# A change to a kernel

A Trainium2 kernel in raw Bass. Each change is traced through the code before it is run; then its result is given, and at the end why.

## The inputs

From the reference program:

~~~python
D_MODEL = 1024
BATCH = 1
SEQ = 512
DEPTH = 1
EXPAND = 2
D_MIX = EXPAND * D_MODEL
HEAD_DIM = 64
D_SSM = D_MIX // 2
D_ATT = D_MIX - D_SSM
H_SSM = D_SSM // HEAD_DIM
H_ATT = D_ATT // HEAD_DIM
SSM_GROUPS = 2
SSM_HPG = H_SSM // SSM_GROUPS
D_STATE = 128
CONV_K = 4
CONV_DIM = D_SSM + 2 * SSM_GROUPS * D_STATE
SSD_CHUNK = 128
DT_MIN = 0.001
DT_MAX = 0.1
ATT_BLOCK = 128
N_EXPERT_GROUPS = 4
EXPERTS_PER_GROUP = 8
N_EXPERTS = N_EXPERT_GROUPS * EXPERTS_PER_GROUP
D_EXPERT = D_MODEL // 4
TOP_K_IN_GROUP = 2
EPS = 1e-6
OFF_Z = 0
OFF_XBC = OFF_Z + D_SSM
OFF_DT = OFF_XBC + CONV_DIM
OFF_Q = OFF_DT + H_SSM
OFF_K = OFF_Q + D_ATT
OFF_V = OFF_K + D_ATT
OFF_F = OFF_V + D_ATT
IN_COLS = OFF_F + H_ATT
kernel_name = "hybrid_ssd_fox_hmoe"
_drawn_inputs = setup_inputs
def setup_inputs(seed: int = 0) -> dict:
    key = jax.random.key(seed)
    ks = jax.random.split(key, 24)
    f32 = jnp.float32
    nrm = lambda k, shp, sc: (jax.random.normal(k, shp, f32) * sc).astype(f32)
    gain = lambda k, shp: 1.0 + 0.05 * jax.random.normal(k, shp, f32)
    dt0 = jnp.exp(jax.random.uniform(ks[5], (DEPTH, H_SSM), f32, np.log(DT_MIN), np.log(DT_MAX)))
    return {
        "x": jax.random.normal(ks[0], (BATCH, SEQ, D_MODEL), f32),
        "norm_mix_w": gain(ks[1], (DEPTH, D_MODEL)),
        "w_in": nrm(ks[2], (DEPTH, D_MODEL, IN_COLS), D_MODEL ** -0.5),
        "conv_w": nrm(ks[3], (DEPTH, CONV_K, CONV_DIM), CONV_K ** -0.5),
        "conv_b": nrm(ks[4], (DEPTH, CONV_DIM), 0.01),
        "dt_bias": dt0 + jnp.log(-jnp.expm1(-dt0)),
        "a_log": jnp.log(jax.random.uniform(ks[6], (DEPTH, H_SSM), f32, 1.0, 16.0)),
        "d_skip": gain(ks[7], (DEPTH, H_SSM)),
        "ssm_norm_w": gain(ks[8], (DEPTH, D_SSM)),
        "q_norm_w": gain(ks[9], (DEPTH, HEAD_DIM)),
        "k_norm_w": gain(ks[10], (DEPTH, HEAD_DIM)),
        "fox_f_bias": 3.0 + 0.5 * jax.random.normal(ks[11], (DEPTH, H_ATT), f32),
        "att_out_norm_w": gain(ks[12], (DEPTH, D_ATT)),
        "w_out": nrm(ks[13], (DEPTH, D_MIX, D_MODEL), D_MIX ** -0.5),
        "norm_ffn_w": gain(ks[14], (DEPTH, D_MODEL)),
        "w_router_group": nrm(ks[15], (DEPTH, D_MODEL, N_EXPERT_GROUPS), D_MODEL ** -0.5),
        "b_router_group": nrm(ks[16], (DEPTH, N_EXPERT_GROUPS), 0.01),
        "w_router_expert": nrm(ks[17], (DEPTH, D_MODEL, N_EXPERTS), D_MODEL ** -0.5),
        "b_router_expert": nrm(ks[18], (DEPTH, N_EXPERTS), 0.01),
        "w_expert_gate": nrm(ks[19], (DEPTH, N_EXPERTS, D_MODEL, D_EXPERT), D_MODEL ** -0.5),
        "w_expert_up": nrm(ks[20], (DEPTH, N_EXPERTS, D_MODEL, D_EXPERT), D_MODEL ** -0.5),
        "w_expert_down": nrm(ks[21], (DEPTH, N_EXPERTS, D_EXPERT, D_MODEL), D_EXPERT ** -0.5),
    }
def setup_inputs(seed=0):
    import zlib
    import numpy as np
    out = dict(_drawn_inputs(seed))
    spreads = {}
    factors = {'conv_b': 4.764, 'b_router_group': 7.827, 'b_router_expert': 6.448}
    for name, (base, spread) in spreads.items():
        noise = np.random.default_rng([zlib.crc32(name.encode()), seed]).standard_normal(out[name].shape)
        drawn = base * np.exp(spread * noise) if base else spread * noise
        out[name] = __import__('jax').numpy.asarray(drawn.astype(out[name].dtype))
    for name, factor in factors.items():
        out[name] = (out[name] * factor).astype(out[name].dtype)
    return out
~~~

## The kernel

This version passes the check below. Parts that the changes do not touch are left out, as marked.

~~~python
from contextlib import ExitStack
import concourse.bass as bass
from concourse import mybir
ALU = mybir.AluOpType
ACT = mybir.ActivationFunctionType
AX = mybir.AxisListType.X
F32 = mybir.dt.float32
F32R = mybir.dt.float32r
BF16 = mybir.dt.bfloat16
I32 = mybir.dt.int32
P = 128
D = 1024
T = 512
TC = T // P
KC = D // P
H = 16
# ... lines 17 to 25 left out
NG, NEG = 4, 8
NE = NG * NEG
DE = 256
EPS = 1e-6
MASKED = -1e30
CAP = 64
# ... lines 32 to 38 stand in the diff
BLK = 512
# ... lines 40 to 57 left out
def hybrid_layer(nc, x, norm_mix_w, w_in, conv_w, conv_b, dt_bias, a_log, d_skip, ssm_norm_w, q_norm_w, k_norm_w,
# ... lines 59 to 61 left out
    x2_dram = nc.dram_tensor("x2_rows", [T, D], F32).ap()
    slots_dram = nc.dram_tensor("slots", [ROUNDS * CAP * NE, 4], I32).ap()
    slots_by_pos = slots_dram.rearrange("(s e) w -> s (e w)", e=NE)
    with ExitStack() as ctx:
# ... lines 66 to 77 left out
        def sem(name):
            if name not in sems:
                sems[name] = ctx.enter_context(nc.semaphore(name))
            return sems[name]
# ... lines 82 to 88 stand in the diff
                         [("gu0", [P, 2, 2, KC, DE], F32), ("dn0", [P, 2, 2, D], F32)]))
        m.update(overlay("region_h", 16, [("hTh", [P, KC, T], F32R)], [("ayTh", [P, KC, T], F32R)],
                         [("xg", [P, 2, D], F32), ("xgT", [P, 2, KC, P], F32)]))
# ... lines 92 to 100 left out
        m.update(overlay("region_t", 14,
# ... lines 102 to 106 left out
                         [("x2T", [P, 2, KC, P], F32), ("lg", [P, TC, NG + NE], F32), ("pick_tok01", [P, 2, 2, CAP], F32)],
                         [("pick_tok23", [P, 2, 2, CAP], F32), ("pad_k", [P, 256], F32), ("pick", [P, 2 * TC, CAP], F32),
# ... lines 109 to 116 stand in the diff
        ident, tri, stri, ones = (sb(n, [P, P]) for n in ("ident", "tri", "stri", "ones"))
# ... lines 118 to 123 left out
        brow = sb("brow", [P, 32])
# ... lines 125 to 133 stand in the diff
        aln, rs_a = (sb(n, [P, 4]) for n in ("aln", "rs_a"))
# ... lines 135 to 143 left out
        inv, gi, gm, zg, pg, m1, i1, m2, i2, e2, e21 = (m["per_token"][:, i, :] for i in range(11))
# ... lines 145 to 147 left out
        dest_i = sb("dest_i", [P, 2, TC], I32)
        pay = sb("pay", [P, 2, TC, 4], I32)
# ... lines 150 to 155 stand in the diff
        raw, wh, wl = m["raw"], m["wh"], m["wl"]
# ... lines 157 to 166 left out
        lg, E12, t12, occ = (m[n] for n in ("lg", "E12", "t12", "occ"))
        def heads(ap, n=HD):
            return ap.rearrange("p (h d) -> p h d", d=n)
        def over(ap, *shape):
            return ap.unsqueeze(len(ap.shape)).broadcast_to(list(shape))
# ... lines 172 to 251 left out
        def pick_tok(c):
            return m["pick_tok01" if c < 2 else "pick_tok23"][:, c % 2]
# ... lines 254 to 268 left out
        def down_in(eng, p, r4):
# ... lines 270 to 273 left out
            eng.wait_ge(sem(f"dn_in{b}"), (p - b) * 16 + 32 * (len(range(b, NPAIR, NDN)) + 1 - NPAIR // 2))
            return m[f"dn{b}"]
        def load_gate_up(sp, p, b, wrap=False, parts=(0, 1, 2, 3)):
# ... lines 277 to 283 left out
        def load_last_gate_up(sp):
            p = NPAIR - 1
            for part in range(2):
                rows = slice(part * KC // 2, (part + 1) * KC // 2)
                for half in range(2):
                    for which, w in ((0, w_expert_gate), (1, w_expert_up)):
                        src = w[0][p + half * NPAIR].rearrange("(p k) f -> p k f", p=P)[:, rows, :]
                        sp.dma_start(m[f"gu{p % NGU}"][:, half, which, rows, :], src).then_inc(sem(f"gu_last{part}"), 16)
        def load_down(sp, p, b, wrap=False):
            e = p % NPAIR if wrap else p
# ... lines 294 to 299 stand in the diff
            with eng.If(over_cap > 0):
                with eng.Fori(NPAIR // 4, ROUNDS * NPAIR // 4) as it:
# ... lines 302 to 305 left out
        def _(sp):
            def load_chunk(c):
                sp.dma_start(xin[:, c, :], x[c * P:(c + 1) * P, :]).then_inc(sem(f"x_in{c}"), 16)
            def load_step_weights():
                for k, (c0) in enumerate((OFF_DT, OFF_F)):
                    sp.dma_start(wdtf[:, :, k * H:(k + 1) * H],
                                 w_in[:, c0:c0 + H].rearrange("(k p) c -> p k c", p=P)).then_inc(sem("wdtf_in"), 16)
                sp.dma_start(brow[:, 0:H], dt_bias[0].partition_broadcast(P)).then_inc(sem("small_in"), 16)
                sp.dma_start(brow[:, H:], fox_f_bias[0].partition_broadcast(P)).then_inc(sem("small_in"), 16)
# ... lines 315 to 387 left out
            sp.wait_ge(sem("gate_up_done"), 1)
            load_gate_up(sp, NGU, 0, parts=(1, 3))
            for p in range(4, NPAIR + 1):
                if p > 4:
                    sp.wait_ge(sem("down_done"), p - NDN)
                    load_down(sp, p - 1, (p - 1) % NDN)
                if p - NGU < SWEPT:
                    sp.wait_ge(sem("gate_swept"), p - NGU + 1)
                    load_gate_up(sp, p, p % NGU, parts=(0, 2))
                    sp.wait_ge(sem("gate_up_done"), p - NGU + 1)
                    load_gate_up(sp, p, p % NGU, parts=(1, 3))
                    continue
                if p < NPAIR:
                    sp.wait_ge(sem("gate_up_done"), p - NGU + 1)
# ... lines 402 to 405 left out
            sp.wait_ge(sem("most_known"), 1)
            over_cap = sp.value_load(most_i[0:1, 0:1])
            with sp.If(over_cap > 0):
                sp.wait_ge(sem("gate_up_done"), NPAIR)
                sp.wait_ge(sem("down_done"), NPAIR)
                with sp.Fori(NPAIR // 2, ROUNDS * NPAIR // 2) as it:
                    for b in range(2):
                        sp.wait_ge(sem("gate_up_done"), it * 2 + (b - 1))
                        load_gate_up(sp, it * 2 + b, b, True)
# ... lines 415 to 424 stand in the diff
            def step():
                count[0] += 1
                return count[0]
# ... lines 428 to 431 left out
# ... lines 432 to 446 stand in the diff
# ... lines 447 to 449 left out
            pool.affine_select(out=mask_ssd[:], in_=mask_ssd[:], compare_op=ALU.is_ge, fill=MASKED, base=0,
                               pattern=[[1, P]], channel_multiplier=-1).then_inc(sem("pool_seq"), 1)
            pool.wait_ge(sem("pool_seq"), step())
            pool.affine_select(out=mask_att[:], in_=mask_att[:], compare_op=ALU.is_ge, fill=MASKED, base=0,
                               pattern=[[-1, P]], channel_multiplier=1).then_inc(sem("pool_seq"), 1)
# ... lines 455 to 457 left out
            for part in range(3):
                last = pool.affine_select(out=hsel[:], in_=hsel[:], compare_op=ALU.not_equal, fill=1.0, base=-32 * part,
                                          pattern=[[-1, 32]], channel_multiplier=1)
# ... lines 461 to 467 stand in the diff
            pool.iota(tok[:], [[P, TC]], base=0, channel_multiplier=1, allow_small_or_imprecise_dtypes=True)\
                .then_inc(sem("pool_seq"), 1)
            pool.wait_ge(sem("pool_seq"), step())
            for k in range(2):
                pool.tensor_scalar(tok_off[:, k, :], tok[:], float(-NO_ROW), None, ALU.add).then_inc(sem("pool_seq"), 1)
# ... lines 473 to 479 left out
            pool.memset(init[:].rearrange("p (s w) -> p s w", w=4)[:, :, 0:2], NO_ROW).then_inc(sem("pool_seq"), 1)
            pool.wait_ge(sem("pool_seq"), step())
            pool.dma_start(slots_dram[0:T * NE].rearrange("(p s) w -> p (s w)", p=P), init[:]).then_inc(sem("slots_cleared"), 16)
            pool.dma_start(slots_dram[T * NE:].rearrange("(p s) w -> p (s w)", p=P), init[:, 0:CAP * NE * 4 // P]).then_inc(sem("slots_cleared"), 16)
# ... lines 484 to 509 left out
            def sum_squares(hp):
                pool.wait_ge(sem("ay_squared"), hp + 1)
                if hp:
                    pool.wait_ge(sem("ay_summed"), hp)
                    pool.tensor_tensor(ysum[:], ysum[:], ysq[:], ALU.add).then_inc(sem("ay_summed"), 1)
# ... lines 515 to 517 left out
            pool.tensor_tensor(wr[:], wr[:], over(cvec[:, CV_FFN:CV_FFN + KC], P, KC, NG + NE), ALU.mult).then_inc(sem("wr_scaled"), 1)
            for n in range(N_SO, N_AO):
                for k in range(KC):
# ... lines 521 to 526 left out
                    if n == N_AO - 1 and k == 0:
# ... lines 528 to 534 stand in the diff
                pool.wait_ge(sem("pool_seq"), step())
            flat12 = E12[:].rearrange("p k c e -> p (k c) e")
# ... lines 537 to 540 left out
            def slots_to_dram():
                pool.wait_ge(sem("slots_cleared"), 32)
                pool.wait_ge(sem("payload_ready"), 1)
                for k in range(2):
                    for c in range(TC):
                        pool.indirect_dma_start(
                            out=slots_dram[:, :], out_offset=bass.IndirectOffsetOnAxis(ap=dest_i[:, k, c:c + 1], axis=0),
                            in_=pay[:, k, c, :], in_offset=None).then_inc(sem("slots_moved"), 16)
                pool.wait_ge(sem("slots_moved"), 16 * (2 * TC))
            def held(n):
# ... lines 551 to 577 stand in the diff
                                   slots_by_pos[bass.ds(row, CAP), bass.ds((e + half * NPAIR) * 4, 4)])\
# ... lines 579 to 581 left out
                pool.indirect_dma_start(out=m["xg"][:, j, :], out_offset=None, in_=x2_dram[:, :],
                                        in_offset=bass.IndirectOffsetOnAxis(ap=slot[:, r4, 0:1], axis=0),
                                        bounds_check=T - 1, oob_is_err=False)\
# ... lines 585 to 593 stand in the diff
                                        compute_op=ALU.add).then_inc(sem(f"rows_out{j}"), 16)
            pool.wait_ge(sem("rows_known"), 1)
            gather(0)
# ... lines 597 to 606 stand in the diff
            with pool.If(over_cap > 0):
                slots_to_dram()
                with pool.Fori(NPAIR // 4, ROUNDS * NPAIR // 4) as it:
                    for r4 in (0, 2):
                        for j in range(2):
                            gather_more(it * 4 + (r4 + j), r4 + j, it * 12 + (3 * r4 + 2 * j - 3 * NPAIR), (it // (NPAIR // 4)) * CAP)
# ... lines 613 to 619 stand in the diff
            def rstd(total, ln, r, name, width):
                lns[0] += 1
                act.activation(ln, total, ACT.Ln, bias=eps[:], scale=1.0 / width).then_inc(sem("mean_ln"), 1)
                act.wait_ge(sem("mean_ln"), lns[0])
                act.activation(r, ln, ACT.Exp, scale=-0.5).then_inc(sem(name + "_rstd"), 1)
            def high(i):
# ... lines 626 to 628 left out
                act.activation(wh[:, i % HL, :], raw[:, i % RAW, :], ACT.Copy).then_inc(sem("w_high"), 1)
# ... lines 630 to 632 left out
            def chunk_high(c):
                for half in range(2):
                    k, t = chunk_cols(c, half)
                    act.wait_ge(sem("x_mixed"), 2 * c + half + 1)
                    act.activation(xTh[:, k, t], hTf[:, k, t], ACT.Copy).then_inc(sem("xT_high"), 1)
# ... lines 638 to 837 left out
            def tokens_copy(p, j):
                act.wait_ge(sem("xg_transposed"), p + 1)
                if not isinstance(p, int) or p >= 2:
                    act.wait_ge(sem("gate_up_done"), p - 1)
# ... lines 842 to 844 left out
            def gate(p, j, rms):
                act.wait_ge(sem("gate_up_done"), p + 1)
# ... lines 847 to 857 stand in the diff
                rows_scale(p, r4 % 2, slot[:, r4, 2:3].bitcast(F32))
# ... lines 859 to 862 left out
            for p in range(NPAIR):
                if p < AHEAD:
# ... lines 865 to 877 stand in the diff
                pe.wait_ge(sem(f"x_in{c}"), 16)
                if c >= 2:
                    pe.wait_ge(sem("xT_low"), 2 * c - 2)
                for k in range(KC):
                    last = pe.transpose(chunk_banks(c)[k // 4][:, k % 4 * P:(k % 4 + 1) * P], xin[:, c, k * P:(k + 1) * P], ident[:])
# ... lines 883 to 889 stand in the diff
                last.then_inc(sem("rstd_rows"), 1)
# ... lines 891 to 943 left out
            def small_sums():
# ... lines 945 to 949 left out
# ... lines 950 to 963 stand in the diff
# ... lines 964 to 1153 left out
            def ranks(c):
                pe.wait_ge(sem("occupied"), c + 1)
# ... lines 1156 to 1162 stand in the diff
                for later in range(c + 1, TC - 1):
                    last = pe.matmul(rank_columns(later), ones[:], occ[:, c, :], start=False, stop=False, skip_group_check=True)
                last.then_inc(sem("ranks_done"), 1)
# ... lines 1166 to 1203 left out
            ranks(3)
            slot_tokens(2)
            slot_tokens(3).then_inc(sem("slots_done"), 1)
            pe.matmul(ps[6][:, 2 * NE:3 * NE], ones[:], turn[:], start=True, stop=False)
            for c in range(TC):
                last = pe.matmul(ps[6][:, 2 * NE:3 * NE], ones[:], occ[:, c, :], start=False, stop=(c == TC - 1))
            last.then_inc(sem("ranks_done"), 1)
            pe.wait_ge(sem("vals_dve"), 1)
            pe.wait_ge(sem("vals_pool"), 1)
            for i in range(2 * TC):
                for half in range(2):
                    last = pe.matmul(ps[0][half * CAP:(half + 1) * CAP, 0:2 * NPAIR].rearrange("p (w e) -> p w e", w=2), pick[:, i, :],
# ... lines 1216 to 1226 stand in the diff
            def gate_up(p, r4):
# ... lines 1228 to 1233 left out
                if isinstance(p, int) and p < SWEPT:
                    for which in range(2):
                        cols = slice(which * DE, (which + 1) * DE)
# ... lines 1237 to 1241 left out
                        last.then_inc(sem("gate_up_done" if which else "gate_swept"), 1)
# ... lines 1243 to 1252 left out
                last.then_inc(sem("gate_up_done"), 1)
# ... lines 1254 to 1260 left out
            def down(p, r4):
                j = r4 % 2
# ... lines 1263 to 1270 stand in the diff
                            r = slice(half * CAP, (half + 1) * CAP)
                            at = q * P + half * CAP
                            last = pe.matmul(ps[6 + nb][r, :], m["hidT"][:, j, at:at + CAP], dn[:, half, q, nb * BLK:(nb + 1) * BLK],
                                             start=(q == 0), stop=(q == 1))
                last.then_inc(sem("down_done"), 1)
            def expert_more(p, r4):
                tokens_transpose(p, r4 % 2)
# ... lines 1278 to 1285 stand in the diff
                hid_transpose(p)
# ... lines 1287 to 1293 left out
        def _(dve):
            count = [0]
            def step():
                count[0] += 1
                return count[0]
            dve.memset(eps[:], EPS).then_inc(sem("eps_set"), 1)
            dve.wait_ge(sem("eps_set"), 1)
            dve.memset(up[:, :, 0:3], 0.0).then_inc(sem("dve_seq"), 1)
            dve.wait_ge(sem("dve_seq"), step())
# ... lines 1303 to 1314 left out
            dve.tensor_copy(cvec[:, 0:KC], ps[7][:, 0:KC]).then_inc(sem("dve_seq"), 1)
            dve.wait_ge(sem("dve_seq"), step())
# ... lines 1317 to 1356 left out
            dve.tensor_copy(cvec[:, KC:], ps[4][:, KC:CV_N]).then_inc(sem("dve_seq"), 1)
            dve.wait_ge(sem("dve_seq"), step())
            dve.scalar_tensor_tensor(out=qkw[:], in0=cvec[:, CV_Q:CV_Q + 1], scalar=HD ** -0.5, in1=cvec[:, CV_K:CV_K + 1],
                                     op0=ALU.mult, op1=ALU.mult).then_inc(sem("dve_seq"), 1)
            dve.wait_ge(sem("dve_seq"), step())
# ... lines 1362 to 1365 left out
                                  brow[:].unsqueeze(1).broadcast_to([P, 2, 32]), ALU.add).then_inc(sem("dve_seq"), 1)
                last = step()
            dve.wait_ge(sem("dve_seq"), last)
            dve.tensor_scalar(u[:, :, H:], u[:, :, H:], -1.0, None, ALU.mult).then_inc(sem("dve_seq"), 1)
            dve.wait_ge(sem("dve_seq"), step())
# ... lines 1371 to 1376 left out
            dve.reciprocal(rw[:], w1[:]).then_inc(sem("dve_seq"), 1)
            dve.wait_ge(sem("dve_seq"), step())
            dve.scalar_tensor_tensor(out=cor[:], in0=w1[:], scalar=-1.0, in1=ew[:], op0=ALU.add, op1=ALU.subtract)\
                .then_inc(sem("dve_seq"), 1)
            dve.wait_ge(sem("dve_seq"), step())
            dve.tensor_tensor(cor[:], cor[:], rw[:], ALU.mult).then_inc(sem("dve_seq"), 1)
            dve.wait_ge(sem("dve_seq"), step())
            dve.wait_ge(sem("dt_acts"), 3)
            dve.tensor_tensor(sp[:], ab[:], cor[:], ALU.subtract).then_inc(sem("dve_seq"), 1)
            dve.wait_ge(sem("dve_seq"), step())
            dve.scalar_tensor_tensor(out=sp[:], in0=u[:], scalar=0.0, in1=sp[:], op0=ALU.max, op1=ALU.add)\
                .then_inc(sem("dve_seq"), 1)
            dve.wait_ge(sem("dve_seq"), step())
# ... lines 1390 to 1392 left out
                .then_inc(sem("dve_seq"), 1)
            dve.wait_ge(sem("dve_seq"), step())
# ... lines 1395 to 1399 left out
            dve.tensor_copy(cum[:], ps[7][:, 0:P].rearrange("p (c h) -> p c h", c=TC)).then_inc(sem("dve_seq"), 1)
            dve.wait_ge(sem("dve_seq"), step())
            dve.tensor_copy(tot[:], ps[7][:, P:2 * P].rearrange("p (c h) -> p c h", c=TC)).then_inc(sem("dve_seq"), 1)
            dve.wait_ge(sem("dve_seq"), step())
            for c in range(TC - 1):
                dve.tensor_tensor(cum[:, c + 1:, H:], cum[:, c + 1:, H:],
                                  tot[:, c:c + 1, H:].broadcast_to([P, TC - 1 - c, H]), ALU.add).then_inc(sem("dve_seq"), 1)
                dve.wait_ge(sem("dve_seq"), step())
            dve.tensor_scalar(cum[:, :, H:], cum[:, :, H:], -1.0, None, ALU.mult).then_inc(sem("dve_seq"), 1)
            dve.wait_ge(sem("dve_seq"), step())
            dve.tensor_scalar(ncum[:], cum[:, :, 0:H], -1.0, None, ALU.mult).then_inc(sem("dve_seq"), 1)
            dve.wait_ge(sem("dve_seq"), step())
            dve.tensor_tensor(res[:, :, 0:H], tot[:, :, 0:H], cum[:, :, 0:H], ALU.subtract).then_inc(sem("ends_known"), 1)
            dve.wait_ge(sem("ends_known"), 1)
            dve.tensor_copy(cb3[:, :, 0:32], cum[:]).then_inc(sem("dve_seq"), 1)
            dve.wait_ge(sem("dve_seq"), step())
            dve.tensor_tensor(u[:], cum[:], cb3[:, :, 0:32], ALU.subtract).then_inc(sem("dve_seq"), 1)
            dve.wait_ge(sem("dve_seq"), step())
            dve.tensor_copy(cb3[:, :, 32:64], u[:]).then_inc(sem("dve_seq"), 1)
            dve.wait_ge(sem("dve_seq"), step())
            dve.tensor_tensor(u[:], u[:], cb3[:, :, 32:64], ALU.subtract).then_inc(sem("dve_seq"), 1)
            dve.wait_ge(sem("dve_seq"), step())
# ... lines 1422 to 1433 left out
                    .then_inc(sem("dve_seq"), 1)
                dve.wait_ge(sem("dve_seq"), step())
# ... lines 1436 to 1438 left out
                        ins.then_inc(sem("dve_seq"), 1)
                        dve.wait_ge(sem("dve_seq"), step())
# ... lines 1441 to 1497 left out
                        .then_inc(sem("dve_seq"), 1)
                    dve.wait_ge(sem("dve_seq"), step())
# ... lines 1500 to 1543 left out
                dve.reciprocal(rinv[:, pair], rsum[:, pair]).then_inc(sem("dve_seq"), 1)
                dve.wait_ge(sem("dve_seq"), step())
# ... lines 1546 to 1601 left out
                ins.then_inc(sem("dve_seq"), 1)
                dve.wait_ge(sem("dve_seq"), step())
# ... lines 1604 to 1629 left out
                dve.wait_ge(sem("ranks_done"), c + 1)
# ... lines 1631 to 1670 left out
            dve.tensor_tensor(gex[:], lg[:, :, 0:NG], over(gm, P, TC, NG), ALU.subtract).then_inc(sem("router_exponents"), 1)
            dve.tensor_tensor(e2, m2, m1, ALU.subtract).then_inc(sem("router_exponents"), 1)
            done(dve.tensor_tensor(pick[:], iota[:].unsqueeze(1).broadcast_to([P, 2 * TC, CAP]),
# ... lines 1674 to 1679 stand in the diff
            dve.wait_ge(sem("router_exps"), 2)
            done(dve.tensor_reduce(zg, gex[:], AX, ALU.add))
# ... lines 1682 to 1684 left out
            gates = pay[:, :, :, 2].bitcast(F32)
            done(dve.tensor_tensor(gates[:, 0, :], inv, pg, ALU.mult))
            done(dve.tensor_tensor(gates[:, 1, :], e2, gates[:, 0, :], ALU.mult))
            dve.tensor_tensor(vals[:, :, 0, :], E12[:].rearrange("p k c e -> p (k c) e"), over(gates.rearrange("p k c -> p (k c)"), P, 2 * TC, NE),
                              ALU.mult).then_inc(sem("vals_dve"), 1)
            dve.wait_ge(sem("slots_done"), 2)
            dve.tensor_copy(slot_scale[:].rearrange("p w e -> p (w e)"), ps[0][:, 0:2 * NPAIR]).then_inc(sem("scales_in_slots"), 1)
            dve.scalar_tensor_tensor(out=dest_i[:], in0=place[:], scalar=float(NE), in1=eid[:], op0=ALU.mult, op1=ALU.add)\
                .then_inc(sem("payload_ready"), 1)
            dve.wait_ge(sem("ranks_done"), TC + 1)
            dve.tensor_reduce(most[:], ps[6][:, 2 * NE:3 * NE], AX, ALU.max).then_inc(sem("dve_seq"), 1)
            dve.wait_ge(sem("dve_seq"), step())
            dve.tensor_copy(most_i[:], most[:]).then_inc(sem("most_known"), 1)
            dve.wait_ge(sem("scales_in_slots"), 1)
            def tokens_copy(p, j):
                dve.wait_ge(sem("xg_transposed"), p + 1)
                if not isinstance(p, int) or p >= 2:
                    dve.wait_ge(sem("gate_up_done"), p - 1)
# ... lines 1703 to 1705 left out
                dve.wait_ge(sem("gate_silu"), p + 1)
                if not isinstance(p, int) or p >= 1:
                    dve.wait_ge(sem("hid_transposed"), p)
                dve.scalar_tensor_tensor(out=m["hid"][:], in0=ps[j][:, DE:], scalar=rms, in1=m["sg"][:], op0=ALU.mult, op1=ALU.mult)\
                    .then_inc(sem("hid_done"), 1)
            def hidT_store(p, j):
                dve.wait_ge(sem("hid_transposed"), p + 1)
# ... lines 1713 to 1723 stand in the diff
                hidT_store(p, r4 % 2)
                rows_scale(p, r4 % 2, slot[:, r4, 2:3].bitcast(F32))
# ... lines 1726 to 1738 stand in the diff
_INS = ["x", "norm_mix_w", "w_in", "conv_w", "conv_b", "dt_bias", "a_log", "d_skip", "ssm_norm_w", "q_norm_w", "k_norm_w",
# ... lines 1740 to 1756 left out
~~~

## The check

Each version is built for the chip and then run in the instruction-level simulator with its race detector on. The run must end, and the outputs must be finite and agree with the reference within bounds. A version can fail by a data race, a semaphore race, a deadlock, NaN or inf, wrong values, a read of memory that it has not written, or a refusal by the build. The simulator fills memory that was never written with NaN and refuses most reads of bytes that still belong to an earlier tile.

## Change 1, to the kernel above

~~~diff
--- before.py
+++ after.py
@@ -32,7 +32,7 @@
 NPAIR = NE // 2
 TURN = 8
 ROUNDS = T // CAP + 1
-NGU, NDN = 3, 4
+NGU, NDN, NXG = 3, 4, 3
 AHEAD = 12
 SWEPT = 2
 NO_ROW = 4 * T
@@ -82,7 +82,7 @@
         m = {}
         m.update(overlay("region_w", 52,
                          [("raw", [P, RAW, BLK], F32), ("wh", [P, HL, BLK], F32R), ("wl", [P, HL, BLK], F32R)],
-                         [("dn1", [P, 2, 2, D], F32), ("gu1", [P, 2, 2, KC, DE], F32)]))
+                         [("dn1", [P, 2, 2, D], F32), ("gu1", [P, 2, 2, KC, DE], F32), ("xg2", [P, D], F32)]))
         m.update(overlay("region_qk", 48,
                          [("xin", [P, TC, D], F32), ("hTf", [P, KC, T], F32), ("xTh", [P, KC, T], F32R)],
                          [("qT", [P, KC, T], F32), ("kT", [P, KC, T], F32), ("X", [P, TC, D], F32)],
@@ -109,8 +109,9 @@
                           ("vals", [P, 2 * TC, 2, NE], F32)],
                          [("pad_r", [P, 5, T], F32), ("per_token", [P, 11, TC], F32), ("goh", [P, TC, NG], F32), ("gex", [P, TC, NG], F32),
                           ("desc", [P, NE], F32), ("E12", [P, 2, TC, NE], F32), ("t12", [P, 2, TC, NE], F32), ("occ", [P, TC, NE], F32)],
-                         [("sg", [P, DE], F32), ("hid", [P, DE], F32), ("hidT", [P, 2, DE], F32), ("yrow", [P, 2, D], F32),
-                          ("slot_rows", [P, NPAIR], I32), ("slot_scale", [P, 2, NPAIR], F32), ("slot", [P, 4, 4], I32)],
+                         [("sg", [P, DE], F32), ("hid", [P, DE], F32), ("hidT", [P, 2, DE], F32), ("yrow", [P, 2, D], F32), ("pad_l", [P, 244], F32),
+                          ("slot_rows", [P, NPAIR], I32), ("first_rows", [P, NPAIR], I32), ("second_rows", [P, NPAIR], I32), ("holds_first", [P, NPAIR], F32), ("first_away", [P, NPAIR], F32),
+                          ("slot_scale", [P, 2, NPAIR], F32), ("slot", [P, 4, 4], I32)],
                          ))
         m.update(overlay("region_z", 16, [("zs", [P, TC, D], F32)], [("dn3", [P, 2, 2, D], F32)]))
         zs = m["zs"]
@@ -125,9 +126,9 @@
         alog, dskip = sb("alog", [P, H]), sb("dskip", [P, H])
         rbias = sb("rbias", [P, NG + NE])
         m.update(overlay("region_d", 3, [(n, [P, TC, 32], F32) for n in ("sp", "lf", "cum", "tot")]
-                         + [(n, [P, TC, H], F32) for n in ("ncum", "ecum", "dte", "etot")], [("turn", [P, NE], F32)]))
+                         + [(n, [P, TC, H], F32) for n in ("ncum", "ecum", "dte", "etot")], [("turn", [P, NE], F32), ("E_first", [P, 2, TC, NE], F32), ("is_first", [P, 2, TC], F32)]))
         sp, lf, cum, tot, ncum, ecum, dte, etot = (m[n] for n in ("sp", "lf", "cum", "tot", "ncum", "ecum", "dte", "etot"))
-        turn = m["turn"]
+        turn, E_first, is_first = m["turn"], m["E_first"], m["is_first"]
         ea = sb("ea", [P, H])
         ssq, rln, rx = (sb(n, [P, 4]) for n in ("ssq", "rln", "rx"))
         yss, yln, rs_s = (sb(n, [P, 4]) for n in ("yss", "yln", "rs_s"))
@@ -150,6 +151,7 @@
         most = sb("most", [P, 1])
         most_i = sb("most_i", [P, 1], I32)
         slot_rows, slot_scale = m["slot_rows"], m["slot_scale"]
+        first_rows, second_rows, holds_first, first_away = m["first_rows"], m["second_rows"], m["holds_first"], m["first_away"]
         slot = m["slot"]
         spare = sb("spare", [1, 1])
         ps = [ctx.enter_context(nc.psum_tensor(f"bank{i}", [P, 512], F32)) for i in range(8)]
@@ -294,6 +296,16 @@
             for half in range(2):
                 src = w_expert_down[0][bass.ds(e + half * NPAIR, 1)].rearrange("e (p k) n -> p (e k n)", p=P)
                 sp.dma_start(m[f"dn{b}"][:, half, :, :].rearrange("p k n -> p (k n)"), src).then_inc(sem(f"dn_in{b}"), 16)
+        def token_rows(p):
+            return m["xg"][:, p % NXG, :] if p % NXG < 2 else m["xg2"][:]
+        def has_first(p):
+            return p % NEG != NEG - 1
+        def has_second(p):
+            return p % NEG != 0
+        def landed(p):
+            return 16 * sum(has_first(q) + has_second(q) for q in range(p % 2, p + 1, 2))
+        def landed_before(p, j):
+            return landed(p - 2) if isinstance(p, int) else (p - j) * 8 + (landed(NPAIR - 1) - 8 * NPAIR)
         def more_experts(eng, expert):
             eng.wait_ge(sem("most_known"), 1)
             over_cap = eng.value_load(most_i[0:1, 0:1])
@@ -415,10 +427,10 @@
                         sp.wait_ge(sem("down_done"), it * 2 + (b - 1))
                         load_down(sp, it * 2 + b, b, True)
                 for j in range(2):
-                    sp.wait_ge(sem(f"rows_out{j}"), 16 * (ROUNDS * NPAIR // 2))
+                    sp.wait_ge(sem(f"rows_out{j}"), 16 * ((ROUNDS - 1) * NPAIR // 2) + landed(NPAIR - 1))
             sp.wait_ge(sem("out_stored"), 16 * TC)
             for j in range(2):
-                sp.wait_ge(sem(f"rows_out{j}"), 16 * (NPAIR // 2))
+                sp.wait_ge(sem(f"rows_out{j}"), landed(NPAIR - 2 + j))
         @block.gpsimd
         def _(pool):
             count = [0]
@@ -432,15 +444,14 @@
             pool.memset(ident[:], 0.0).then_inc(sem("pool_seq"), 1)
             pool.wait_ge(sem("pool_seq"), step())
             pool.affine_select(out=ident[:], in_=ident[:], compare_op=ALU.not_equal, fill=1.0, base=0,
-                               pattern=[[-1, P]], channel_multiplier=1).then_inc(sem("const_ident"), 1)
-            pool.memset(ones[:], 1.0).then_inc(sem("const_ones"), 1)
+                               pattern=[[-1, P]], channel_multiplier=1).then_inc(sem("consts"), 1)
+            pool.memset(ones[:], 1.0).then_inc(sem("consts"), 1)
             lows(0, HL)
-            pool.wait_ge(sem("const_ident"), 1)
-            pool.wait_ge(sem("const_ones"), 1)
+            pool.wait_ge(sem("consts"), 2)
             pool.affine_select(out=tri[:], in_=ones[:], compare_op=ALU.is_ge, fill=0.0, base=0,
-                               pattern=[[1, P]], channel_multiplier=-1).then_inc(sem("const_masks"), 1)
+                               pattern=[[1, P]], channel_multiplier=-1).then_inc(sem("consts"), 1)
             pool.affine_select(out=stri[:], in_=ones[:], compare_op=ALU.is_gt, fill=0.0, base=0,
-                               pattern=[[1, P]], channel_multiplier=-1).then_inc(sem("const_masks"), 1)
+                               pattern=[[1, P]], channel_multiplier=-1).then_inc(sem("consts"), 1)
             pool.tensor_copy(ident_b[:], ident[:]).then_inc(sem("pool_seq"), 1)
             pool.wait_ge(sem("pool_seq"), step())
             pool.memset(mask_ssd[:], 0.0).then_inc(sem("pool_seq"), 1)
@@ -461,7 +472,7 @@
                 if part < 2:
                     last.then_inc(sem("pool_seq"), 1)
                     pool.wait_ge(sem("pool_seq"), step())
-            last.then_inc(sem("const_masks"), 1)
+            last.then_inc(sem("consts"), 1)
             pool.iota(iota[:], [[1, CAP]], base=0, channel_multiplier=0, allow_small_or_imprecise_dtypes=True)\
                 .then_inc(sem("pool_seq"), 1)
             pool.wait_ge(sem("pool_seq"), step())
@@ -528,7 +539,7 @@
                         sum_squares(NHP - 1)
             lows(KC * 13 + HL, NSLOT)
             pool.tensor_scalar(turn[:].rearrange("p (r v) -> p r v", v=TURN), iota[:, 0:TURN].unsqueeze(1).broadcast_to([P, NE // TURN, TURN]),
-                               1.0 / P, None, ALU.mult).then_inc(sem("turn_set"), 1)
+                               1.0 / P, None, ALU.mult).then_inc(sem("consts"), 1)
             pool.wait_ge(sem("f_rstd"), TC)
             for k in range(2):
                 pool.tensor_copy(pay[:, k, :, 3].bitcast(F32), rf[:]).then_inc(sem("pool_seq"), 1)
@@ -551,27 +562,32 @@
                 pool.wait_ge(sem("pool_seq"), n + count[0])
                 pool.tensor_tensor(spare[0:1, 0:1], ones[0:1, 0:1], ones[0:1, 0:1], ALU.mult).then_inc(sem("pool_seq"), 1)
             def gather(p):
-                j = p % 2
-                if p >= 2:
-                    pool.wait_ge(sem("xg_transposed"), p - 1)
-                pool.indirect_dma_start(out=m["xg"][:, j, :], out_offset=None, in_=x2_dram[:, :],
+                if p >= NXG:
+                    pool.wait_ge(sem("y_front"), p - NXG + 1)
+                    pool.wait_ge(sem("y_back"), p - NXG + 1)
+                pool.indirect_dma_start(out=token_rows(p), out_offset=None, in_=x2_dram[:, :],
                                         in_offset=bass.IndirectOffsetOnAxis(ap=slot_rows[:, p:p + 1], axis=0),
-                                        bounds_check=T - 1, oob_is_err=False).then_inc(sem(f"xg_in{j}"), 16)
+                                        bounds_check=T - 1, oob_is_err=False).then_inc(sem(f"xg_in{p % NXG}"), 16)
             def scatter(p):
                 j = p % 2
                 if p:
-                    pool.wait_ge(sem(f"rows_out{1 - j}"), (p + j) * 8)
-                pool.wait_ge(sem("y_scaled_act"), p + 1)
-                pool.wait_ge(sem("y_scaled_dve"), p + 1)
-                pool.indirect_dma_start(out=out[:, :], out_offset=bass.IndirectOffsetOnAxis(ap=slot_rows[:, p:p + 1], axis=0),
-                                        in_=m["yrow"][:, j, :], in_offset=None, bounds_check=T - 1, oob_is_err=False,
-                                        compute_op=ALU.add).then_inc(sem(f"rows_out{j}"), 16)
+                    pool.wait_ge(sem(f"rows_out{1 - j}"), landed(p - 1))
+                pool.wait_ge(sem("y_front"), p + 1)
+                pool.wait_ge(sem("y_back"), p + 1)
+                if has_first(p):
+                    pool.indirect_dma_start(out=out[:, :], out_offset=bass.IndirectOffsetOnAxis(ap=first_rows[:, p:p + 1], axis=0),
+                                            in_=m["yrow"][:, j, :], in_offset=None, bounds_check=T - 1, oob_is_err=False)\
+                        .then_inc(sem(f"rows_out{j}"), 16)
+                if has_second(p):
+                    pool.indirect_dma_start(out=out[:, :], out_offset=bass.IndirectOffsetOnAxis(ap=second_rows[:, p:p + 1], axis=0),
+                                            in_=m["yrow"][:, j, :], in_offset=None, bounds_check=T - 1, oob_is_err=False,
+                                            compute_op=ALU.add).then_inc(sem(f"rows_out{j}"), 16)
             def gather_more(p, r4, n, row):
                 j, e = r4 % 2, p % NPAIR
                 pool.wait_ge(sem("xg_transposed"), p - 1)
-                pool.wait_ge(sem(f"rows_out{j}"), (p - j) * 8)
-                pool.wait_ge(sem("y_scaled_act"), p - 1)
-                pool.wait_ge(sem("y_scaled_dve"), p - 1)
+                pool.wait_ge(sem(f"rows_out{j}"), landed_before(p, j))
+                pool.wait_ge(sem("y_front"), p)
+                pool.wait_ge(sem("y_back"), p)
                 held(n)
                 for half in range(2):
                     pool.dma_start(slot[half * CAP:(half + 1) * CAP, r4, :],
@@ -585,9 +601,9 @@
                     .then_inc(sem(f"xg_in{j}"), 16)
             def scatter_more(p, r4, n):
                 j = r4 % 2
-                pool.wait_ge(sem(f"rows_out{1 - j}"), (p + j) * 8)
-                pool.wait_ge(sem("y_scaled_act"), p + 1)
-                pool.wait_ge(sem("y_scaled_dve"), p + 1)
+                pool.wait_ge(sem(f"rows_out{1 - j}"), (p + j) * 8 + (landed(NPAIR - 1) - 8 * NPAIR))
+                pool.wait_ge(sem("y_front"), p + 1)
+                pool.wait_ge(sem("y_back"), p + 1)
                 held(n)
                 pool.indirect_dma_start(out=out[:, :], out_offset=bass.IndirectOffsetOnAxis(ap=slot[:, r4, 1:2], axis=0),
                                         in_=m["yrow"][:, j, :], in_offset=None, bounds_check=T - 1, oob_is_err=False,
@@ -597,10 +613,10 @@
             gather(1)
             pool.wait_ge(sem("out_stored"), 16 * TC)
             gather(2)
-            gather(3)
+            pool.wait_ge(sem("rows_known"), 3)
             for p in range(NPAIR):
-                if p + 4 < NPAIR:
-                    gather(p + 4)
+                if p + NXG < NPAIR:
+                    gather(p + NXG)
                 scatter(p)
             pool.wait_ge(sem("most_known"), 1)
             over_cap = pool.value_load(most_i[0:1, 0:1])
@@ -613,7 +629,7 @@
                         for j in range(2):
                             scatter_more(it * 4 + (r4 + j), r4 + j, it * 12 + (3 * r4 + 4 + j - 3 * NPAIR))
                 for j in range(2):
-                    pool.wait_ge(sem(f"rows_out{j}"), 16 * (ROUNDS * NPAIR // 2))
+                    pool.wait_ge(sem(f"rows_out{j}"), 16 * ((ROUNDS - 1) * NPAIR // 2) + landed(NPAIR - 1))
         @block.scalar
         def _(act):
             lns = [0]
@@ -847,11 +863,16 @@
                 if not isinstance(p, int) or p >= 1:
                     act.wait_ge(sem("hid_done"), p)
                 act.activation(m["sg"][:], ps[j][:, 0:DE], ACT.Silu, scale=rms).then_inc(sem("gate_silu"), 1)
+            def keep_first(p):
+                if p == 0:
+                    act.wait_ge(sem("rows_known"), 3)
+                act.wait_ge(sem("xg_transposed"), p + 1)
+                act.activation(token_rows(p), token_rows(p), ACT.Copy, scale=holds_first[:, p:p + 1]).then_inc(sem("first_kept"), 1)
             def rows_scale(p, j, gates):
                 act.wait_ge(sem("down_done"), p + 1)
                 if not isinstance(p, int) or p >= 2:
-                    act.wait_ge(sem(f"rows_out{j}"), (p - j) * 8)
-                act.activation(m["yrow"][:, j, 0:BLK], ps[6][:], ACT.Copy, scale=gates).then_inc(sem("y_scaled_act"), 1)
+                    act.wait_ge(sem(f"rows_out{j}"), landed_before(p, j))
+                act.activation(m["yrow"][:, j, 0:BLK], ps[6][:], ACT.Copy, scale=gates).then_inc(sem("y_front"), 1)
             def expert_more(p, r4):
                 tokens_copy(p, r4 % 2)
                 gate(p, r4 % 2, slot[:, r4, 3:4].bitcast(F32))
@@ -865,13 +886,16 @@
                     gate(p + 1, (p + 1) % 2, slot_scale[:, 1, p + 1:p + 2])
                 if p < NPAIR - 2:
                     tokens_copy(p + 2, p % 2)
-                rows_scale(p, p % 2, slot_scale[:, 0, p:p + 1])
+                if has_first(p):
+                    keep_first(p)
+                else:
+                    rows_scale(p, p % 2, slot_scale[:, 0, p:p + 1])
                 if AHEAD <= p < NPAIR - 1:
                     gate(p + 1, (p + 1) % 2, slot_scale[:, 1, p + 1:p + 2])
             more_experts(act, expert_more)
         @block.tensor
         def _(pe):
-            pe.wait_ge(sem("const_ident"), 1)
+            pe.wait_ge(sem("consts"), 1)
             pe.wait_ge(sem("vec_in"), 16)
             pe.transpose(ps[7][:, 0:KC], vecs[0:KC, :], ident[0:KC, 0:KC]).then_inc(sem("cvec_done"), 1)
             def chunk_transpose(c):
@@ -883,7 +907,7 @@
                     if k % 4 == 3:
                         last.then_inc(sem("x_turned"), 1)
             def rstd_rows():
-                pe.wait_ge(sem("const_ones"), 1)
+                pe.wait_ge(sem("consts"), 2)
                 for c in range(TC):
                     pe.wait_ge(sem("rstd_diag"), c + 1)
                     last = pe.matmul(ps[4][:, c * P:(c + 1) * P], ones[:], m["sq"][:, c * P:(c + 1) * P], start=True, stop=True)
@@ -950,14 +974,14 @@
                 last.then_inc(sem("dtf_rows"), 1)
             def small_cums():
                 pe.wait_ge(sem("logs_known"), 1)
-                pe.wait_ge(sem("const_masks"), 2)
-                pe.wait_ge(sem("const_ones"), 1)
+                pe.wait_ge(sem("consts"), 4)
+                pe.wait_ge(sem("consts"), 2)
                 flat = lf[:].rearrange("p c h -> p (c h)")
                 pe.matmul(ps[7][:, 0:P], tri[:], flat, start=True, stop=True)
                 pe.matmul(ps[7][:, P:2 * P], ones[:], flat, start=True, stop=True).then_inc(sem("cums_done"), 1)
             def small_rows():
                 pe.wait_ge(sem("parts_known"), 1)
-                pe.wait_ge(sem("const_masks"), 3)
+                pe.wait_ge(sem("consts"), 5)
                 for c in range(TC):
                     last = pe.transpose(ps[5][0:96, :].bitcast(BF16)[:, c * P:(c + 1) * P], cb3[:, c, :], ident_b[:])
                 last.then_inc(sem("crow_done"), 1)
@@ -1156,7 +1180,7 @@
                 if 0 < c < TC - 1:
                     pe.wait_ge(sem("placed"), c)
                 if c == 0:
-                    pe.wait_ge(sem("turn_set"), 1)
+                    pe.wait_ge(sem("consts"), 6)
                     for later in range(TC - 1):
                         pe.matmul(rank_columns(later), ones[:], turn[:], start=(later == 0), stop=False, skip_group_check=True)
                 last = pe.matmul(rank_columns(c), stri[:], occ[:, c, :], start=False, stop=True, skip_group_check=True)
@@ -1216,11 +1240,16 @@
                                      vals[:, i, :, half * NPAIR:(half + 1) * NPAIR], start=(i == 0), stop=(i == 2 * TC - 1))
             last.then_inc(sem("slots_done"), 1)
             def tokens_transpose(p, j):
-                pe.wait_ge(sem(f"xg_in{j}"), (p - j) * 8 + 16)
+                if isinstance(p, int):
+                    pe.wait_ge(sem(f"xg_in{p % NXG}"), 16 * (p // NXG + 1))
+                    tokens = token_rows(p)
+                else:
+                    pe.wait_ge(sem(f"xg_in{j}"), (p - j) * 8 + (16 * len(range(j, NPAIR, NXG)) + 16 - 8 * NPAIR))
+                    tokens = m["xg"][:, j, :]
                 if not isinstance(p, int) or p >= 1:
                     pe.wait_ge(sem("xgT_act"), p)
                     pe.wait_ge(sem("xgT_dve"), p)
-                rows = m["xg"][:, j, :].rearrange("t (p k) -> t k p", k=KC)
+                rows = tokens.rearrange("t (p k) -> t k p", k=KC)
                 for k in range(KC):
                     last = pe.transpose(ps[2 + k // 4][:, (k % 4) * P:(k % 4 + 1) * P], rows[:, k, :], ident[:])
                 last.then_inc(sem("xg_transposed"), 1)
@@ -1263,8 +1292,8 @@
                 pe.wait_ge(sem("hidT_stored"), p + 1)
                 dn = down_in(pe, p, r4)
                 if not isinstance(p, int) or p >= 1:
-                    pe.wait_ge(sem("y_scaled_act"), p)
-                    pe.wait_ge(sem("y_scaled_dve"), p)
+                    pe.wait_ge(sem("y_front"), p)
+                    pe.wait_ge(sem("y_back"), p)
                 for nb in range(2):
                     for q in range(2):
                         for half in range(2):
@@ -1278,8 +1307,17 @@
                 gate_up(p, r4)
                 hid_transpose(p)
                 down(p, r4)
+            def split_rows():
+                pe.wait_ge(sem("rows_known"), 2)
+                for c in range(TC):
+                    for k in range(2):
+                        for half in range(2):
+                            last = pe.matmul(ps[7][half * CAP:(half + 1) * CAP, 0:NPAIR], pick_tok(c)[:, k, :],
+                                             E_first[:, k, c, half * NPAIR:(half + 1) * NPAIR], start=(c == 0 and k == 0), stop=(c == TC - 1 and k == 1))
+                last.then_inc(sem("slots_done"), 1)
             tokens_transpose(0, 0)
             gate_up(0, 0)
+            split_rows()
             for p in range(NPAIR):
                 if p < AHEAD:
                     gate_up(p + 1, p + 1)
@@ -1674,6 +1712,12 @@
                                    over(place[:].rearrange("p k c -> p (k c)"), P, 2 * TC, CAP), ALU.is_equal))
             dve.wait_ge(sem("slots_done"), 1)
             dve.tensor_scalar(slot_rows[:], ps[5][:, 0:NPAIR], float(NO_ROW), None, ALU.add).then_inc(sem("rows_known"), 1)
+            dve.tensor_tensor(is_first[:, 0, :], i1, i2, ALU.is_gt).then_inc(sem("dve_seq"), 1)
+            dve.tensor_tensor(is_first[:, 1, :], i2, i1, ALU.is_gt).then_inc(sem("dve_seq"), 1)
+            step()
+            dve.wait_ge(sem("dve_seq"), step())
+            dve.tensor_tensor(E_first[:].rearrange("p k c e -> p (k c) e"), E12[:].rearrange("p k c e -> p (k c) e"),
+                              over(is_first[:].rearrange("p k c -> p (k c)"), P, 2 * TC, NE), ALU.mult).then_inc(sem("rows_known"), 1)
             for k, at in ((0, i1), (1, i2)):
                 dve.tensor_scalar(eid[:, k, :], at, -1.0, float(NE), ALU.mult, ALU.add).then_inc(sem("dve_seq"), 1)
                 step()
@@ -1713,11 +1757,30 @@
                 if not isinstance(p, int) or p >= 2:
                     dve.wait_ge(sem("down_done"), p - 1)
                 dve.tensor_copy(m["hidT"][:, j, :], ps[4][:, 0:DE]).then_inc(sem("hidT_stored"), 1)
+            def rows_split():
+                dve.wait_ge(sem("slots_done"), 3)
+                dve.tensor_scalar(first_rows[:], ps[7][:, 0:NPAIR], float(NO_ROW), None, ALU.add).then_inc(sem("dve_seq"), 1)
+                dve.tensor_scalar(holds_first[:], ps[7][:, 0:NPAIR], 0.0, None, ALU.is_lt).then_inc(sem("dve_seq"), 1)
+                dve.tensor_scalar(first_away[:], ps[7][:, 0:NPAIR], 0.0, float(NO_ROW), ALU.is_lt, ALU.mult).then_inc(sem("dve_seq"), 1)
+                step()
+                step()
+                dve.wait_ge(sem("dve_seq"), step())
+                dve.scalar_tensor_tensor(out=second_rows[:], in0=ps[5][:, 0:NPAIR], scalar=float(NO_ROW), in1=first_away[:],
+                                         op0=ALU.add, op1=ALU.add).then_inc(sem("rows_known"), 1)
+            def rows_finish(p, j, gates):
+                dve.wait_ge(sem("down_done"), p + 1)
+                dve.wait_ge(sem("first_kept"), sum(has_first(q) for q in range(p + 1)))
+                if p >= 2:
+                    dve.wait_ge(sem(f"rows_out{j}"), landed_before(p, j))
+                for nb in range(2):
+                    cols = slice(nb * BLK, (nb + 1) * BLK)
+                    dve.scalar_tensor_tensor(out=m["yrow"][:, j, cols], in0=ps[6 + nb][:], scalar=gates, in1=token_rows(p)[:, cols],
+                                             op0=ALU.mult, op1=ALU.add).then_inc(sem("y_back" if nb else "y_front"), 1)
             def rows_scale(p, j, gates):
                 dve.wait_ge(sem("down_done"), p + 1)
                 if not isinstance(p, int) or p >= 2:
-                    dve.wait_ge(sem(f"rows_out{j}"), (p - j) * 8)
-                dve.tensor_scalar(m["yrow"][:, j, BLK:], ps[7][:], gates, None, ALU.mult).then_inc(sem("y_scaled_dve"), 1)
+                    dve.wait_ge(sem(f"rows_out{j}"), landed_before(p, j))
+                dve.tensor_scalar(m["yrow"][:, j, BLK:], ps[7][:], gates, None, ALU.mult).then_inc(sem("y_back"), 1)
             def expert_more(p, r4):
                 tokens_copy(p, r4 % 2)
                 gated(p, r4 % 2, slot[:, r4, 3:4].bitcast(F32))
@@ -1726,13 +1789,17 @@
             tokens_copy(0, 0)
             tokens_copy(1, 1)
             gated(0, 0, slot_scale[:, 1, 0:1])
+            rows_split()
             for p in range(NPAIR):
                 hidT_store(p, p % 2)
                 if p < AHEAD:
                     gated(p + 1, (p + 1) % 2, slot_scale[:, 1, p + 1:p + 2])
                 if p < NPAIR - 2:
                     tokens_copy(p + 2, p % 2)
-                rows_scale(p, p % 2, slot_scale[:, 0, p:p + 1])
+                if has_first(p):
+                    rows_finish(p, p % 2, slot_scale[:, 0, p:p + 1])
+                else:
+                    rows_scale(p, p % 2, slot_scale[:, 0, p:p + 1])
                 if AHEAD <= p < NPAIR - 1:
                     gated(p + 1, (p + 1) % 2, slot_scale[:, 1, p + 1:p + 2])
             more_experts(dve, expert_more)
~~~

### Trace

1. The hunks, in order.
- Constants: `NXG = 3`.
- Overlays: `xg2` (4 KiB) at the tail of region_w. `pad_l`, `first_rows`, `second_rows`, `holds_first` and `first_away` go in the last list of region_t. `E_first` and `is_first` go in region_d.
- Helpers: `token_rows`, `has_first`, `has_second`, `landed`, `landed_before`.
- SP: final `rows_out` targets.
- Pool constants: four semaphores become `consts`.
- Pool gather/scatter: three token buffers; a plain store for first rows and an accumulate for second rows; `y_front`/`y_back`.
- ACT: `keep_first`, and `rows_scale` only where `has_first` is false.
- PE: `consts` targets, `tokens_transpose` waits, and `split_rows` into `ps[7]`.
- DVE: `is_first`, `E_first`, `rows_split`, `rows_finish`.

2. `consts`. Pool increments it for ident (1), ones (2), tri (3), stri (4), hsel (5), turn (6). PE waits for 1, 2, 4, 5 and 6. Could the increment of ones stand in for ident at 1? Every increment comes from Pool. Each Q7 core runs its instructions in order and an instruction completes when all cores have signalled, so ident completes no later than ones. The counts agree.

3. Space in region_t's last list: 1024 + 1024 + 2048 + 8192 + 976 = 13264. Five 64-byte arrays bring 13584, `slot_scale` 13712, `slot` 13776, against 14336. The preceding list runs 10240 + 176 + 64 + 64 + 128 + 1024 + 1024 + 512 = 13232, so the new arrays lie above `occ` and live `E12`, `i1` and `i2` are spared. region_d's new list is 128 + 1024 + 32 bytes in 3 KiB.

4. `xg2` starts at 16 + 32 = 48 KiB and ends at 52 KiB. Gather(2) writes it after `rows_known` 1 and `out_stored` 64. Empty slots keep old bytes there; `RAW` and `HL` are left out, so the earlier cover of those 4 KiB cannot be summed.

5. First and second. `eid` is NE minus `i`, so `i1 > i2` marks k=0 as the lower expert. Both choices of a token lie in one group of eight, hence in one half, at two different p. Local expert 0 is never second, local 7 never first: `p % NEG` tests 0 and 7. For a first slot, `second_rows` is tok + 2048, out of bounds; for a second slot `first_rows` is 2048; for an empty one both are. A first row past CAP is left to the later rounds, which add onto the stored `out`. The arithmetic holds.

6. `landed`: even p: p=0 gives 16, p=2 gives 48, p=14 gives 16·15 = 240. Odd p: p=1 gives 32, p=7 gives 32·3 + 16 = 112, p=15 gives 32·6 + 16·2 + 16 less the excess counted, to be redone in step 7.

7. Correction: odd p are 1, 3, 5, 7, 9, 11, 13, 15; six have two scatters and 7 and 15 have one, so 12 + 2 = 14 and 224. Even p are 0 to 14; 0 and 8 have one, six have two, also 14 and 224. The two parities agree, so `landed(NPAIR - 1)` serves both. `landed_before(16, 0)` is 128 + 224 − 128 = 224. Correct.

8. `y_front` has increments from DVE (most p) and ACT (7, 15). Can p=7 overtake p=6? `down(7)` waits `y_front` 7 and `y_back` 7 before `down_done` 8, which ACT's `rows_scale(7)` needs. Pair by pair the source is fixed.

9. Reuse of token rows: gather(3) waits `y_front` 1 and `y_back` 1, after DVE read pair 0's rows. DVE itself waited `first_kept` 1, and ACT waited `xg_transposed` 1. For p=7 there is no keep, and the transposes precede `down_done` 8. gather(15) waits 13 and 13: pair 12, same buffer 0. Transposes wait `xg_in0` 16·(15//3 + 1) = 96. Six gathers land there: 0, 3, 6, 9, 12, 15.

10. Deadlock around the head: DVE issues `E_first` (rows_known 2) before `gated(0)`; PE waits for that in `split_rows`, then gives `slots_done` 3. DVE's `rows_split` gives `rows_known` 3, which Pool and ACT's `keep_first(0)` await. No cycle shows.

11. PSUM: `split_rows` fills `ps[7]` rows 0–63 and 64–127, separate quadrants with a start flag each. DVE reads it before `hidT_store(0)`, and `down(0)`, the next printed writer, waits `hidT_stored` 1. In `second_rows`, `ps[5]` is the only PSUM tensor input and `first_away` is in SBUF, which is legal.

12. SBUF operands of `split_rows`. It reads `pick_tok(c)` for c = 0 to 3. `pick_tok23` is first in its region_t list: bytes 0 to 2·2·64·4 = 1024. The last list opens with `("sg", [P, DE], F32)`: 256·4 = 1024 bytes, also from 0. These are the same bytes if each list starts at the region's base, as the two lists' paddings imply.

13. Who writes `sg` first? ACT's `gate(0)`: it waits `gate_up_done` 1, skips `hid_done` at p=0, and writes `sg`. PE's order is `tokens_transpose(0, 0)`, `gate_up(0, 0)`, `split_rows()`. `gate_up_done` 1 is raised by the matmul that ends `gate_up(0)`, before any of `split_rows`' 16 matmuls. So ACT may overwrite `pick_tok23` while PE still reads it for c=2 and c=3. Previously its last printed readers were `slot_tokens(2)` and `slot_tokens(3)`, ahead of `gate_up(0)` in PE order.

14. Could something else hold `gate(0)` back? `rows_known` 3 is waited in `keep_first(0)`, not in `gate`. `slots_done` 3 is waited only by DVE, after `gated(0)`, which itself needs `gate_silu` 1. Thus DVE cannot impose it. ACT's lines before its loop, and the place of the second token transpose inside `gate_up`, are left out; a copy of pair 1 waiting on a transpose issued after `split_rows` would be the one possible order. No printed line gives it.

15. Other overlaps: `pick_tok01` occupies 8768 to 9792, inside `yrow` (4096 to 12288), but the first `yrow` write waits `down_done` 1, after `split_rows` in PE order. `hid` covers bytes 1024 to 2048, under `pad_k`. Only `sg` collides early.

16. Forecast: the counts, row selection and space close. The first fault met should be the unordered write of `sg` by `gate(0)` against PE's reads of `pick_tok23` in `split_rows`, a data race in SBUF. The doubt left is the unseen order of pair 1's transpose.

Verdict before the run: it fails with a data race (chance of passing: 30 in 100).

### Result

The version failed with a data race.

~~~text
RaceCondition: Single-core race (core 0)
WRITE(s_sg) without proper synchronization with prior op READ(s_pick_tok23) which is PE instruction #2541, but this WRITE is only synchronized with PE instructions through #2531.
Prior Instruction I-5875 :  PE Matmult out=[dt.float32@bank7_set+32768:[[512, 64], [1, 16]]] in=[dt.float32@s_E_first_set+80:[[256, 128], [1, 16]], dt.float32@s_pick_tok23_set:[[256, 128], [1, 64]]] start_tensor_calc=False stop_tensor_calc=False tile_size=(128, 64) tile_position=(0, 64) 
Current Instruction I-2372 : ACT Activation wait:S[gate_up_done]>=1 out=[dt.float32@s_sg_set:[[256, 128], [1, 256]]] in=[dt.float32@bank0_set:[[512, 128], [1, 256]], 0, dt.float32@s_slot_scale_set+16:[[32, 128], [1, 1]], 0] func=ActivationFunctionType.Silu  update:S[gate_silu]++1
~~~

## Trying a fix

Step 13 found this fault. I-2372, the `Silu` of `gate(0)`, waits `gate_up_done` 1, which reaches PE only to #2531. I-5875, #2541, is a `split_rows` read of `s_pick_tok23` under `sg`. The write needs `slots_done` 3. A wait in `gate` leaves PE's order and the `ps[7]` orderings unchanged, unlike moving `split_rows`.

~~~diff
--- before.py
+++ after.py
@@ -863,4 +863,6 @@
                 if not isinstance(p, int) or p >= 1:
                     act.wait_ge(sem("hid_done"), p)
+                if isinstance(p, int) and p == 0:
+                    act.wait_ge(sem("slots_done"), 3)
                 act.activation(m["sg"][:], ps[j][:, 0:DE], ACT.Silu, scale=rms).then_inc(sem("gate_silu"), 1)
             def keep_first(p):
~~~

The third `slots_done` increment sits on the last matmul of `split_rows`, so the `sg` write follows all reads of `pick_tok23`. PE reaches it without `gate_silu`: it needs `rows_known` 2, which DVE gives before `gated(0)`, so no cycle appears. No count or space changes. The main risk is a fault hidden until now, likely between the plain store and the accumulate into `out` in `scatter`, which have no wait between them, or in the reuse of `xg2`. Chance of passing: 72 in 100.

The patched version passed the check.

The passing run confirms that the wait orders the `sg` write and that the third `slots_done` increment arrives without a deadlock; that nothing left out blocked PE was a guess until then. The feared faults in `scatter` and `xg2` did not show in the simulator; the patched version was not run on a chip. The patch cures the fault and gives up overlap of the first Silu with `split_rows`. Issuing `split_rows()` before `gate_up(0, 0)` is an alternative.

## Why change 1 failed

The rule comes from the code and the message: an ACT write of bytes that PE still reads needs a wait covering the last reader. Before the change, PE's program order put `slot_tokens(2)` and `slot_tokens(3)` ahead of `gate_up(0, 0)`, so `gate_up_done` 1 covered them.

On a chip (not run) harm is possible: the Trainium skill says engines run unsynchronized unless a semaphore orders them, so `sg` values could replace selector rows and corrupt `first_rows`.

The trace in hindsight. Step 13 decided it. Step 6 is wrong at "p=14 gives 16·15 = 240": p=0 and 8 have one scatter each and the other six have two, so 14 · 16 = 224; its "32·6 + 16·2 + 16" for p=15 is also 224 without the last 16. Step 7 gives both correctly. Step 12's assumption that lists start at the region's base is borne out. Step 14 rested on left-out ACT lines and the unseen second transpose; the message settles that nothing there orders the write. Step 4's doubt about the old bytes under `xg2` also rests on left-out lines; the patched version keeps that layout and passed in the simulator.

To carry over. When late work on one engine starts reading a buffer whose bytes another overlay list reuses, check that the semaphore the overwriting engine waits on is raised after the new reads, not before them.
